# A change to a kernel

A Trainium2 kernel in raw Bass. Each change is traced through the code before it is run; then its result is given, and at the end why.

## The inputs

From the reference program:

~~~python
D_MODEL = 1024
BATCH = 1
SEQ = 1024
DEPTH = 1
GRID_W = 64
CTX_LEN = 256
D_MIX = D_MODEL
F_WIDTH = D_MIX // 4
N_FGROUPS = 4
FGROUP_DIM = F_WIDTH // N_FGROUPS
SSD_WIDTH = D_MIX - F_WIDTH
SSD_HEAD_DIM = 64
SSD_HEADS = SSD_WIDTH // SSD_HEAD_DIM
SSD_GROUPS = 4
HEADS_PER_GROUP = SSD_HEADS // SSD_GROUPS
D_STATE = 128
BC_WIDTH = SSD_GROUPS * D_STATE
CONV_DIM = SSD_WIDTH + 2 * BC_WIDTH
D_CONV = 7
CHUNK = 128
XBC_OFF = F_WIDTH + SSD_WIDTH
IN_WIDTH = XBC_OFF + CONV_DIM + 2 * SSD_HEADS
D_FF = -(-8 * D_MODEL // (3 * 256)) * 256
N_MOD = 6
EPS = 1e-6
DEPTH_2 = 2
N_MIXERS = 2
N_ATTN_LAYERS = (DEPTH_2 + 1) // 2
N_POOL_LAYERS = DEPTH_2 // 2
N_HEADS = 16
QK_NOPE_DIM = 64
QK_ROPE_DIM = 32
V_HEAD_DIM = 64
Q_LORA_RANK = 256
KV_LORA_RANK = 128
ROPE_THETA = 10000.0
Q_BLOCK = 128
POOL_WINDOWS = (2, 4, 8, 16)
N_POOL_GROUPS = 4
POOL_GROUP_DIM = D_MODEL // N_POOL_GROUPS
N_EXPERT_GROUPS = 8
EXPERTS_PER_GROUP = 8
TOP_K_IN_GROUP = 2
D_EXPERT = 256
LN_EPS = 1e-5
def setup_inputs(seed=0):
    out = dict(first_inputs(seed))
    for name, value in second_inputs(seed + 1).items():
        if name != "x":
            out[name + "_2"] = value
    return out
def setup_inputs(seed=0):
    import zlib
    import numpy as np
    out = dict(_drawn_inputs(seed))
    spreads = {}
    factors = {'ctx': 3.363,
     'b_ada': 2.746,
     'conv_b': 6.462,
     'd_skip': 7.714,
     'mla_q_norm_2': 8.0,
     'mla_kv_norm_2': 8.0,
     'pool_b_2': 3.255,
     'moe_b_grp_2': 21.82,
     'moe_b_exp_2': 24.087}
    for name, (base, spread) in spreads.items():
        noise = np.random.default_rng([zlib.crc32(name.encode()), seed]).standard_normal(out[name].shape)
        drawn = base * np.exp(spread * noise) if base else spread * noise
        out[name] = __import__('jax').numpy.asarray(drawn.astype(out[name].dtype))
    for name, factor in factors.items():
        out[name] = (out[name] * factor).astype(out[name].dtype)
    return out
~~~

## The kernel

This version passes the check below. Parts that the changes do not touch are left out, as marked.

~~~python
from contextlib import ExitStack
import numpy as np
import concourse.bass as bass
from concourse import mybir
F32 = mybir.dt.float32
F32R = mybir.dt.float32r
I32 = mybir.dt.int32
U32 = mybir.dt.uint32
BF16 = mybir.dt.bfloat16
ALU = mybir.AluOpType
ACT = mybir.ActivationFunctionType
AX = mybir.AxisListType
ds = bass.ds
P = 128
L = 1024
D = 1024
LC = 256
NT = L // P
NTC = LC // P
KD = D // P
NMOD = 6
FW = 256
SW = 768
HD = 64
NH = 12
NG = 4
HPG = NH // NG
CONV = 1792
# ... lines 29 to 31 left out
ROW = 64
DT0 = FW + SW + CONV
INW = DT0 + 2 * NH
DFF = 2816
KF = DFF // P
# ... lines 37 to 41 left out
QL, KVL, RD = 256, 128, 32
# ... lines 43 to 50 left out
C_ID, C_UP, C_LO, C_SUP, C_NEG, C_IOTA, C_TOK, C_CB, C_SB, C_FREQ = 0, 128, 256, 384, 512, 640, 768, 784, 912, 1040
# ... lines 52 to 56 left out
def constant_table():
# ... lines 58 to 69 left out
    for g in range(2):
        s = slice(64 * g, 64 * g + 64)
        t[s, C_CB + 64 * g:C_CB + 64 * g + 64] = np.cos(a) / 256
        t[s, C_SB + 64 * g:C_SB + 64 * g + 64] = -np.sin(a) / 256
    t[:, C_FREQ:C_FREQ + 16] = (10000.0 ** (-np.arange(0, 32, 2, dtype=np.float32) / np.float32(32))).astype(np.float32)
    t[:, C_POOL:C_POOL + 16] = 1.0 / (np.arange(16) + 1)
    t[:, C_THR:C_THR + 8] = P * (np.arange(8) + 1)
    return t
def dft_table():
    n = np.arange(L)
    a = 2 * np.pi * (np.outer(n, n) % L) / L
# ... lines 81 to 104 stand in the diff
        with nc.Block() as block:
            @block.sync
            def _(sp):
                sp.dma_start(K.cst[:, :], A["consts"]).then_inc(small, 16)
                at = 0
                for name, n in vecs:
                    v = A[name]
# ... lines 112 to 159 stand in the diff
                    act.drain()
                act.wait_ge(var, 1)
                act.activation(rs[:, :], ss[:, :], ACT.Sqrt).then_inc(root, 1)
                act.wait_ge(inv, 1)
                for t in range(NTT):
# ... lines 165 to 199 stand in the diff
              for t in range(0, n, 4) for k in range(KD)]
    NBK = 4
    with ExitStack() as ctx:
        ss = sums if sums is not None else ctx.enter_context(nc.sbuf_tensor(tag + "_ss", [P, n_tiles], F32))
        rs = ctx.enter_context(nc.sbuf_tensor(tag + "_rs", [P, n_tiles], F32))
        junk = ctx.enter_context(nc.sbuf_tensor(tag + "_junk", [P, D], F32))
        sq, var, root, inv, scaled = (K.sem(tag + n) for n in ("_sq", "_var", "_root", "_inv", "_scaled"))
        full = [ctx.enter_context(nc.sbuf_tensor(f"{tag}_full{i}", [P, 512], F32)) for i in range(4)] if split else None
        stored, s_full, s_hi, s_lo = (K.sem(tag + n) for n in ("_stored", "_full", "_hi", "_lo"))
        tr, ev_v, ev_a = K.sem(tag + "_tr"), K.sem(tag + "_ev_v"), K.sem(tag + "_ev_a")
        def bank(g):
            return K.ps[g % NBK]
        with nc.Block() as block:
            @block.sync
            def _(sp):
                if ahead:
                    ahead(sp)
                if store is not None:
                    sp.dma_start(store.rearrange("(t p) n -> p t n", p=P), src[:, 0:NT, :]).then_inc(stored, 16)
                    sp.wait_ge(stored, 16)
            @block.scalar
            def _(act):
                if src is not None:
                    for t in range(n_tiles if sums is None else 0):
                        act.activation(junk[:, :], src[:, t, :], ACT.Square, accum_out=ss[:, t:t + 1]).then_inc(sq, 1)
# ... lines 225 to 227 left out
                for g, (k, t0, t, n, dst, A_, B_) in enumerate(groups):
                    if split:
                        act.wait_ge(tr, g + 1)
                        if g >= 4:
                            act.wait_ge(s_lo, g - 3)
                        act.activation(full[g % 4][:, :], bank(g), ACT.Identity, scale=A_[:, k:k + 1], bias=B_[:, k:k + 1]).then_inc(s_full, 1)
                    elif g % 2 == 1:
                        act.wait_ge(tr, g + 1)
# ... lines 236 to 238 left out
            def _(dve):
                if src is not None:
# ... lines 241 to 246 left out
                    for t in range(n_tiles):
                        dve.tensor_scalar(norm[:, t, :], src[:, t, :], rs[:, t:t + 1], None, ALU.mult).then_inc(scaled, 1)
                for g, (k, t0, t, n, dst, A_, B_) in enumerate(groups):
                    if split:
                        dve.wait_ge(s_hi, g + 1)
                        cols = slice(t * P, (t + n) * P)
                        dve.tensor_tensor(split[1][:, k, cols], full[g % 4][:, :], split[0][:, k, cols].bitcast(F32), ALU.subtract).then_inc(s_lo, 1)
                    elif g % 2 == 0:
                        dve.wait_ge(tr, g + 1)
# ... lines 256 to 264 left out
            def _(pe):
                for g, (k, t0, t, n, dst, A_, B_) in enumerate(groups):
# ... lines 267 to 270 left out
                    if src is not None:
                        pe.wait_ge(scaled, t0 + t + n)
                    for j in range(n):
                        last = pe.transpose(bank(g)[:, j * P:(j + 1) * P], norm[:, t0 + t + j, k * P:(k + 1) * P],
                                            K.cst[:, C_ID:C_ID + P])
                    last.then_inc(tr, 1)
def projection_weights(K):
# ... lines 278 to 288 stand in the diff
    sp.dma_start(K.wu, w_dram[:, :, 0:FW]).then_inc(K.u_in, 16)
def projections(nc, K, A):
# ... lines 291 to 297 stand in the diff
        def sb(n, s, d=F32):
            return ctx.enter_context(nc.sbuf_tensor("pj_" + n, s, d))
        wbuf = sb("w", [P, 2, KD, P])
        cw = sb("cw", [P, NCV, TAPS])
        cb = K.cols[:, COL_CB:COL_CB + NCV]
        RW = ROW + 2 * HALF
        pad = [sb(f"pad{s}", [P, L // ROW, RW]) for s in range(2)]
        padc = [sb(f"padc{s}", [P, LC + 2 * HALF]) for s in range(2)]
        acc = [sb(f"acc{s}", [P, L // ROW, ROW]) for s in range(2)]
# ... lines 307 to 318 stand in the diff
                sp.dma_start(cw[:, :, :], A["conv_w"][0].rearrange("(m p) t -> p m t", p=P)).then_inc(s_in, 16)
# ... lines 320 to 325 stand in the diff
                        sp.dma_start(wbuf[:, s], w_dram[:, :, ds(FW + SW + (i + base) * 2 * P + s * P, P)]).then_inc(w_in[s], 16)
                with sp.Fori(0, NCTX) as i:
                    pair(i, 0)
                with sp.Fori(0, NCV // 2 - NCTX) as i:
                    pair(i, NCTX)
            @block.tensor
            def _(pe):
                for s in range(2):
                    pe.sem_inc(mm[s], 1)
                pe.wait_ge(K.dt_in, 16)
                for t in range(NT + NTC):
                    h = HT[:, :, t * P:(t + 1) * P] if t < NT else HTc[:, :, (t - NT) * P:(t - NT + 1) * P]
                    for k in range(KD):
                        last = pe.matmul(ps[6][:, t * 24:(t + 1) * 24], h[:, k, :], wdt[:, k, :], start=k == 0, stop=k == KD - 1)
                last.then_inc(dt_mm, 1)
                pe.wait_ge(z_in, 32)
                for t in range(NT):
                    if t >= 2:
                        pe.wait_ge(z_ev, t - 1)
                    for h, n in ((0, 512), (1, 256)):
                        for k in range(KD):
# ... lines 347 to 352 stand in the diff
                    for h in range(2):
                        for k in range(KD):
# ... lines 355 to 360 stand in the diff
                        pe.wait_ge(v_ev, t - 1)
                    for m in range(2):
                        last = pe.matmul(ps[4 + t % 2][:, m * 256:(m + 1) * 256], uT[:, m, t * P:(t + 1) * P],
                                         K.cst[:, C_CB:C_CB + 256], start=True, stop=True)
                    last.then_inc(v_mm, 1)
                def pair(i, base, with_ctx):
                    for s in range(2):
                        pe.wait_ge(w_in[s], (i + base + 1) * 16)
                        pe.wait_ge(padded[s], i + base + 1)
                        for h in range(2):
                            for k in range(KD):
                                last = pe.matmul(ps[3 * s + h][:, :], wbuf[:, s, k, :], HT[:, k, h * 512:(h + 1) * 512],
                                                 start=k == 0, stop=k == KD - 1)
                        if with_ctx:
                            for k in range(KD):
                                last = pe.matmul(ps[3 * s + 2][:, 0:LC], wbuf[:, s, k, :], HTc[:, k, :],
                                                 start=k == 0, stop=k == KD - 1)
                        last.then_inc(mm[s], 1)
# ... lines 379 to 383 left out
            def _(act):
                for t in range(NT):
                    act.wait_ge(z_mm, t + 1)
                    act.activation(ZT[:, t, 0:512], ps[2 * (t % 2)][:, :], ACT.Silu)
                    act.activation(ZT[:, t, 512:768], ps[2 * (t % 2) + 1][:, 0:256], ACT.Silu).then_inc(z_ev, 1)
                for n in range(4):
                    act.wait_ge(u_mm, n + 1)
                    act.activation(uT[:, n // 2, (n % 2) * 512:(n % 2) * 512 + 512], ps[n][:, :], ACT.Copy).then_inc(u_ev, 1)
                for t in range(NT):
                    act.wait_ge(v_mm, t + 1)
                    act.activation(V[:, t, :], ps[4 + t % 2][:, :], ACT.Copy).then_inc(v_ev, 1)
                act.wait_ge(zero, 1)
                act.wait_ge(v_ev, NT)
                for s in range(2):
                    act.sem_inc(padded[s], 1)
                def pair(i, base, with_ctx):
                    for s in range(2):
                        act.wait_ge(mm[s], i + base + 2)
# ... lines 402 to 410 left out
                        last = act.activation(XF[:, ds(m, 1), :], acc[s][:, :, :].rearrange("p (o r) n -> p o (r n)", o=1), ACT.Silu)
                        if with_ctx:
                            last = act.activation(XFc[:, ds(m, 1), :], accc[s][:, :].rearrange("p (o n) -> p o n", o=1), ACT.Silu)
                        last.then_inc(silud[s], 1)
                with act.Fori(0, NCTX) as i:
                    pair(i, 0, True)
                with act.Fori(0, NCV // 2 - NCTX) as i:
                    pair(i, NCTX, False)
            @block.gpsimd
            def _(pool):
# ... lines 421 to 433 stand in the diff
                def pair(i, base, with_ctx):
                    for s in range(2):
                        m = (i + base) * 2 + s
                        dve.wait_ge(padded[s], i + base + 2)
                        dve.wait_ge(silud[s], i + base + 1)
                        for tap in range(TAPS):
                            w = cw[:, ds(m, 1), tap]
                            if tap == 0:
                                last = dve.tensor_scalar(acc[s][:, :, :], pad[s][:, :, 0:ROW], w, cb[:, ds(m, 1)], ALU.mult, ALU.add)
                                if with_ctx:
                                    last = dve.tensor_scalar(accc[s][:, :], padc[s][:, 0:LC], w, cb[:, ds(m, 1)], ALU.mult, ALU.add)
                            else:
                                last = dve.scalar_tensor_tensor(out=acc[s][:, :, :], in0=pad[s][:, :, tap:tap + ROW], scalar=w,
                                                         in1=acc[s][:, :, :], op0=ALU.mult, op1=ALU.add)
# ... lines 448 to 457 left out
def ssd(nc, K, A):
    XF, XFc, TOK, ps, cst = K.XF, K.XFc, K.TOK, K.ps, K.cst
    Y = XF[:, 0:6, :].rearrange("p a b -> p (a b)").rearrange("p (t n) -> p t n", n=SW)
    K.Y = Y
    ident = cst[:, C_ID:C_ID + P]
    xfc = XFc[:, :, :].rearrange("p a b -> p (a b)")
    NTT = NT + NTC
# ... lines 465 to 471 left out
    with ExitStack() as ctx:
        def sb(n, s, d=F32):
            return ctx.enter_context(nc.sbuf_tensor("sd_" + n, s, d))
        dt, dA, cs, ecs, W, Eend = (sb(n, [P, NTT, 24]) for n in ("dt", "dA", "cs", "ecs", "W", "Eend"))
# ... lines 476 to 493 left out
        with nc.Block() as block:
            @block.tensor
            def _(pe):
                def to_tokens(n):
# ... lines 498 to 503 left out
                    last.then_inc(tr, 1)
# ... lines 505 to 698 left out
def mixer_output(nc, K, A):
    Y, ZT, V, HT, X, ps = K.Y, K.ZT, K.V, K.HT, K.X, K.ps
    ident = K.cst[:, C_ID:C_ID + P]
    wo = K.XF[:, 6:14, :]
    NJ = SW // P
    with ExitStack() as ctx:
        def sb(n, s, d=F32):
            return ctx.enter_context(nc.sbuf_tensor("mo_" + n, s, d))
# ... lines 707 to 711 left out
        x_in = [K.sem(f"mo_x{s}") for s in range(2)]
        (wo_in, four, gat, sq, sqd, rt, inv, nrm, tr, eva, evv, f_ev, mm, cpy, sq2, var2, rt2, fin, addd) = (K.sem("mo_" + n) for n in (
            "woin", "four", "gat", "sq", "sqd", "rt", "inv", "nrm", "tr", "eva", "evv", "fev", "mm", "cpy", "sq2", "var2", "rt2", "fin", "addd"))
# ... lines 715 to 817 left out
def load_gate_up(sp, A, w_raw, w_in, i, s, free=None):
    for j, name in enumerate(("w_gate", "w_up")):
        if free:
            free(j)
        src = A[name][0].rearrange("(k p) n -> p k n", p=P)
        sp.dma_start(w_raw[j][:, :, :], src[:, :, ds(i * 2 * P + s * P, P)]).then_inc(w_in[j], 16)
def gate_up(nc, K, A, HH, HL, w_raw, w_in, mid, d_raw, d_in):
    ps = K.ps
    UNITS = 2 * KF
    wd_dram = A["w_down"][0].rearrange("(f p) n -> p f n", p=P)
    with ExitStack() as ctx:
        def sb(n, s, d=F32):
            return ctx.enter_context(nc.sbuf_tensor("gu_" + n, s, d))
        w_hi = [sb(f"hi{j}", [P, KD, P], F32R) for j in range(2)]
        w_lo = [sb(f"lo{j}", [P, KD, P], F32R) for j in range(2)]
        u_hi, u_lo, u_mm = (K.sem("gu_" + n) for n in ("uhi", "ulo", "umm"))
# ... lines 834 to 910 left out
def down(nc, K, A, mid, d_raw, d_in):
    ps, X = K.ps, K.X
    GRP, HALFL = 4, 512
    wd_dram = A["w_down"][0].rearrange("(f p) n -> p f n", p=P)
    with ExitStack() as ctx:
        def sb(n, s, d=F32):
            return ctx.enter_context(nc.sbuf_tensor("dn_" + n, s, d))
# ... lines 918 to 924 left out
        prod, d_hi, d_lo, x_in, sq, var, rt, inv, fin, scl = (K.sem("dn_" + n) for n in (
            "prod", "dhi", "dlo", "xin", "sq", "var", "rt", "inv", "fin", "scl"))
        def steps(eng, body, q, first, last):
            def one(f, i, s):
# ... lines 929 to 938 left out
        with nc.Block() as block:
            @block.sync
            def _(sp):
                sp.dma_start(X, K.xrow.rearrange("(t p) n -> p t n", p=P)).then_inc(x_in, 16)
                def load(q, f, n, slot, occ):
                    sp.wait_ge(d_lo, n + (-3))
                    sp.dma_start(d_raw[slot], wd_dram[:, ds(f, 1), :]).then_inc(d_in[slot], 16)
# ... lines 946 to 948 left out
            def _(pe):
                pe.sem_inc(prod, 4)
                def product(q, f, n, slot, occ):
                    first, last = isinstance(f, int) and f == 0, isinstance(f, int) and f == KF - 1
# ... lines 953 to 964 left out
            def _(act):
                def split(q, f, n, slot, occ):
# ... lines 967 to 969 left out
                    act.activation(mh[slot][:, :, :], mid[:, ds(f, 1), q * HALFL:(q + 1) * HALFL], ACT.Copy).then_inc(d_hi, 1)
                def square_sums(q):
                    act.wait_ge(prod, KF * (q + 1) + 4)
                    for t in range(q * GRP, (q + 1) * GRP):
# ... lines 974 to 976 left out
                        act.sem_inc(sq, 1)
# ... lines 978 to 985 left out
            def _(dve):
                def split(q, f, n, slot, occ):
                    dve.wait_ge(d_hi, n + 1)
                    dve.tensor_tensor(dl[slot][:, :], d_raw[slot][:, 0, :], dh[slot][:, :].bitcast(F32), ALU.subtract)
                    dve.tensor_tensor(ml[slot][:, :, :], mid[:, ds(f, 1), q * HALFL:(q + 1) * HALFL], mh[slot][:, :, :].bitcast(F32), ALU.subtract).then_inc(d_lo, 1)
# ... lines 991 to 1011 left out
            def _(pool):
                pool.wait_ge(x_in, 16)
# ... lines 1014 to 1016 left out
def first_block(nc, K, A, lasting):
    with ExitStack() as ctx, ExitStack() as x_ctx, ExitStack() as h_ctx, ExitStack() as mid_ctx:
        def right(stack, n, s, d=F32):
            return stack.enter_context(nc.sbuf_tensor(n, s, d, side="right"))
        K.x_ss = right(ctx, "x_ss", [P, NT])
        K.G1, K.G2 = right(ctx, "G1", [P, D]), right(ctx, "G2", [P, D])
        xreg = right(x_ctx, "x1", [P, 10 * D])
        K.XC = xreg[:, :].rearrange("p (t n) -> p t n", n=D)
        K.X = K.XC[:, 0:NT, :]
        K.ZT = xreg[:, 0:NT * SW].rearrange("p (t n) -> p t n", n=SW)
        K.V = xreg[:, NT * SW:NT * SW + NT * 512].rearrange("p (t n) -> p t n", n=512)
        hreg = right(h_ctx, "h1", [P, 10 * D])
# ... lines 1029 to 1044 stand in the diff
        with ExitStack() as h_split:
            HH, HL = (h_split.enter_context(nc.sbuf_tensor(n, [P, KD, L], F32R)) for n in ("h_hi", "h_lo"))
            w_raw = [h_split.enter_context(nc.sbuf_tensor(f"gu_raw{j}", [P, KD, P], F32)) for j in range(2)]
            w_in = [K.sem(f"gu_w{j}") for j in range(2)]
            with nc.sbuf_tensor("ffn_norm", [P, NT, D], F32) as xn:
                rms_to_feature_major(nc, K, "ffn", K.X, xn, [(0, NT, None, K.A2, K.B2)], store=K.xrow, split=(HH, HL), sums=K.x_ss,
                                     ahead=lambda sp: load_gate_up(sp, A, w_raw, w_in, 0, 0))
            x_ctx.close()
            mid = right(mid_ctx, "mid", [P, KF, L])
# ... lines 1054 to 1056 left out
        K.X = lasting.enter_context(nc.sbuf_tensor("x2", [P, NT, D], F32))[:, :, :]
        down(nc, K, A, mid, d_raw, d_in)
def layer_norm(nc, K, A, tag, i, j, store, transpose=True, combine=False, router=None):
    X, HT, ps = K.X, K.HT, K.ps
    NR = 8 + NE
    with ExitStack() as ctx:
        def sb(n, s, d=F32):
            return ctx.enter_context(nc.sbuf_tensor(tag + n, s, d))
# ... lines 1065 to 1071 left out
        gb_in, var, root, rstd, normed, scaled, bd, stored, tr, ev, g0, used, wr_in, lg = (K.sem(tag + n) for n in (
            "gb_in", "var", "root", "rstd", "normed", "scaled", "bd", "stored", "tr", "ev", "g0", "used", "wr_in", "lg"))
        y_in = [K.sem(tag + f"y_in{s}") for s in range(NY)]
        with nc.Block() as block:
            @block.sync
            def _(sp):
                if combine:
                    src = K.yrow.rearrange("(t p c) n -> t p c n", p=P, c=2)
                    for t in range(NY):
                        sp.dma_start(y[:, t], src[t]).then_inc(y_in[t], 16)
                sp.dma_start(g[:, :], A["ln_g_2"][i, j:j + 1, :].to_broadcast([P, D])).then_inc(gb_in, 16)
                sp.dma_start(b[:, :], A["ln_b_2"][i, j:j + 1, :].to_broadcast([P, D])).then_inc(gb_in, 16)
# ... lines 1084 to 1086 left out
                for t in range(NT):
                    if combine and t + NY < NT:
                        sp.wait_ge(used, t + 1)
                        sp.dma_start(y[:, t % NY], src[t + NY]).then_inc(y_in[t % NY], 16)
# ... lines 1091 to 1138 left out
            def _(act):
                def copy_turned(t):
                    for h in range(2):
                        n = 2 * t + h
                        act.wait_ge(tr, n + 1)
                        act.activation(HT[:, 4 * h:4 * h + 4, t * P:(t + 1) * P], ps[n % 4][:, :].rearrange("p (k q) -> p k q", q=P), ACT.Copy).then_inc(ev, 1)
# ... lines 1145 to 1184 left out
def latents(nc, K, A):
    X, HT, ps, cst = K.X, K.HT, K.ps, K.cst
    ident = cst[:, C_ID:C_ID + P]
# ... lines 1188 to 1190 left out
    with ExitStack() as ctx:
        def sb(n, s, d=F32):
            return ctx.enter_context(nc.sbuf_tensor("la_" + n, s, d))
# ... lines 1194 to 1202 left out
        (w_in, p_in, pr, tr0, ev0, mm, ev, sq, var, rt, rc, nm, rope, sins, tr, eva, evv, vmm, ve, one) = (K.sem("la_" + n) for n in (
            "w_in", "p_in", "pr", "tr0", "ev0", "mm", "ev", "sq", "var", "rt", "rc", "nm", "rope", "sins", "tr", "eva", "evv", "vmm", "ve", "one"))
        src = [(lat, 0), (lat, P), (lat, QL), (KR, 0), (T3, 0)]
        with nc.Block() as block:
# ... lines 1207 to 1248 left out
            def _(act):
# ... lines 1250 to 1267 left out
                for n in range(0, 10, 2):
                    act.wait_ge(tr, n + 1)
                    f = n // 2
                    if f < 3:
                        dst = K.CQ[:, f, 0:512] if f < 2 else K.CKV[:, 0:512]
# ... lines 1273 to 1285 left out
            def _(dve):
# ... lines 1287 to 1335 left out
                for n in range(1, 10, 2):
                    dve.wait_ge(tr, n + 1)
                    f = n // 2
                    if f < 3:
                        dst = K.CQ[:, f, 512:1024] if f < 2 else K.CKV[:, 512:1024]
# ... lines 1341 to 1346 left out
def attention(nc, K, A):
    ps, cst = K.ps, K.cst
    ident = cst[:, C_ID:C_ID + P]
    OT = K.HT
    cT = [2, 4, 6, 8, 9, 10, 11, 12]
    with ExitStack() as ctx:
        def sb(n, s, d=F32):
            return ctx.enter_context(nc.sbuf_tensor("at_" + n, s, d))
# ... lines 1355 to 1357 left out
        zero = sb("zero", [P, 2, 16])
# ... lines 1359 to 1362 left out
        mxc, nmx, sums, rs = (sb(n, [P, NT]) for n in ("mxc", "nmx", "sums", "rs"))
        w_in = [K.sem(f"at_w{s}") for s in range(2)]
# ... lines 1365 to 1536 left out
def attention_output(nc, K, A):
    O, X, ps = K.HT, K.X, K.ps
    OF = K.VV
    with ExitStack() as ctx:
        tr, ev, mm, done = (K.sem("ao_" + n) for n in ("tr", "ev", "mm", "done"))
# ... lines 1542 to 1574 left out
def mla(nc, K, A):
    with ExitStack() as ctx:
        def sb(n, s, d=F32):
            return ctx.enter_context(nc.sbuf_tensor("mla_" + n, s, d))
        K.CQ, K.CKV, K.KT, K.CS = sb("CQ", [P, 2, L]), sb("CKV", [P, L]), sb("KT", [P, L]), sb("CS", [P, L])
        K.VV = sb("VV", [P, NT, D])
        K.wo_in = K.sem("mla_wo_in")
        with nc.sbuf_tensor("mla_WKV", [P, AH, P], F32) as K.WKV:
            latents(nc, K, A)
        K.WO = sb("WO", [P, KD, D])
        attention(nc, K, A)
        attention_output(nc, K, A)
def expert_weights(sp, K, A, layer, e, slot, sem):
    for j, name in enumerate(("moe_w1_2", "moe_w3_2")):
        src = A[name][layer][ds(e, 1)].rearrange("e (k p) n -> p (e k) n", p=P)
        sp.dma_start(K.W13[slot][:, :, j, :], src).then_inc(sem, 16)
    src = A["moe_w2_2"][layer][ds(e, 1)].rearrange("e (k p) n -> p (e k) n", p=P)
# ... lines 1592 to 1594 left out
def routing(nc, K, A, layer, tag):
    ps, cst = K.ps, K.cst
    NR = 8 + NE
    with ExitStack() as ctx:
        def sb(n, s, d=F32):
            return ctx.enter_context(nc.sbuf_tensor(tag + n, s, d))
        br = sb("br", [P, NR])
# ... lines 1602 to 1611 left out
        one, before = sb("one", [P, P], BF16), sb("before", [P, P], BF16)
# ... lines 1613 to 1618 left out
        w_in, sub, exd, a_ok, rmm, oh_ok, tmm, ones_ok, vi = (K.sem(tag + n) for n in (
            "w_in", "sub", "exd", "a_ok", "rmm", "oh_ok", "tmm", "ones", "vi"))
# ... lines 1621 to 1771 left out
def experts(nc, K, A, layer, tag, first, count, w_in, w_base):
    ps, cst = K.ps, K.cst
    ident = cst[:, C_ID:C_ID + P]
# ... lines 1775 to 1790 left out
        def wait(eng, sem, b, n, least=0):
# ... lines 1792 to 1945 left out
def moe(nc, K, A, layer):
    with ExitStack() as ctx:
        def sb(n, s, d=F32):
            return ctx.enter_context(nc.sbuf_tensor(f"moe{layer}_" + n, s, d))
        K.W13 = [sb(f"W13_{s}", [P, KD, 2, DE]) for s in range(4)]
        K.W2 = [sb(f"W2_{s}", [P, 2, D]) for s in range(4)]
# ... lines 1952 to 1957 left out
def pool_mixer(nc, K, A):
    HT, X, ps, cst = K.HT, K.X, K.ps, K.cst
    with ExitStack() as ctx:
        def sb(n, s, d=F32):
            return ctx.enter_context(nc.sbuf_tensor("pm_" + n, s, d))
# ... lines 1963 to 1967 left out
        w_in, pooled, mm, biased, scaled, done = (K.sem("pm_" + n) for n in ("w_in", "pooled", "mm", "biased", "scaled", "done"))
        with nc.Block() as block:
# ... lines 1970 to 1976 left out
            def _(dve):
                for g, win in enumerate(WINS):
                    src = HT[:, 2 * g:2 * g + 2, :]
                    x, sh, n = src, 1, 0
                    while sh < win:
                        dst = bufs[n % 2]
# ... lines 1983 to 2024 left out
def second_block(nc, K, A, lasting):
    K.yrow = nc.dram_tensor("yrow", [2 * L, D], F32).ap()
    K.ew_in = [K.sem(f"ew_in{s}", lasting=True) for s in range(4)]
    K.ew_base = 0
    K.clear()
    K.hreg = lasting.enter_context(nc.sbuf_tensor("hreg", [P, 9 * D], F32))[:, :]
    K.HT = K.hreg[:, 0:KD * L].rearrange("p (k t) -> p k t", t=L)
    with ExitStack() as ctx:
        def sb(n, s, d=F32):
            return ctx.enter_context(nc.sbuf_tensor(n, s, d))
        K.GT = sb("GT", [P, 2, NT])
        K.EO = sb("EO", [P, OVER + 1], I32)
        K.SIDX, K.GIDX = sb("SIDX", [P, NB], I32), sb("GIDX", [P, NB], I32)
# ... lines 2038 to 2050 left out
def semaphore_pool(nc):
    held = []
    def sem(name, lasting=False):
        s = nc.alloc_semaphore(name=name)
        if not lasting:
            held.append(s)
        return s
    def clear():
        nc.clear_and_free_semaphores(held[:])
        nc.all_engine_barrier()
        held.clear()
    return sem, clear
def build(nc, A):
    with ExitStack() as ctx:
        def sb(n, s, d=F32):
            return ctx.enter_context(nc.sbuf_tensor(n, s, d))
        K = Memory()
        K.sem, K.clear = semaphore_pool(nc)
        K.psum = ctx.enter_context(nc.psum_tensor("psum", [P, 8, 512], F32))
        K.ps = [K.psum[:, i, :] for i in range(8)]
        K.cst = sb("cst", [P, C_W])
        K.cols = sb("cols", [P, NCOL])
        K.A1, K.B1, K.A1c, K.B1c, K.A2, K.B2 = (sb(n, [P, KD]) for n in ("A1", "B1", "A1c", "B1c", "A2", "B2"))
        K.xrow = nc.dram_tensor("xrow", [L, D], F32).ap()
# ... lines 2075 to 2085 left out
    arrays, A = {}, {}
# ... lines 2087 to 2090 left out
        A[name] = nc.dram_tensor(f"in_{name}", a.shape, mybir.dt.from_np(a.dtype), kind="ExternalInput").ap()
# ... lines 2092 to 2096 left out
~~~

## The check

Each version is built for the chip and then run in the instruction-level simulator with its race detector on. The run must end, and the outputs must be finite and agree with the reference within bounds. A version can fail by a data race, a semaphore race, a deadlock, NaN or inf, wrong values, a read of memory that it has not written, or a refusal by the build. The simulator fills memory that was never written with NaN and refuses most reads of bytes that still belong to an earlier tile.

## Change 1, to the kernel above

~~~diff
--- before.py
+++ after.py
@@ -81,24 +81,21 @@
     return np.stack([np.cos(a), np.sin(a)], 1).astype(np.float32)
 def modulation(nc, K, A):
     NTT = NT + NTC
-    NCH, W, NBUF = NMOD * D // 512, 512, 3
     with ExitStack() as ctx:
         def sb(n, s, d=F32):
             return ctx.enter_context(nc.sbuf_tensor("ada_" + n, s, d))
-        wbuf = sb("w", [P, NBUF, KD, W])
+        more = sb("w", [P, 3, 4 * 512])
+        slabs = [K.hraw[:, i * 2048:(i + 1) * 2048] for i in range(5)] + [more[:, i, :] for i in range(3)]
         rows = sb("rows", [NCOL, P])
-        mod = sb("mod", [2, NMOD * D])
-        bada = sb("bada", [2, NMOD * D])
-        cT = sb("cT", [P, 16])
-        modT = sb("modT", [P, 48, 2])
+        mod = sb("mod", [P, 512])
+        bada = sb("bada", [P, 512])
+        modT = sb("modT", [P, 16, 2])
         small, rows_t, cols_ok, silu_ok = K.sem("small_in"), K.sem("rows_t"), K.sem("cols_ok"), K.sem("silu_ok")
-        w_in = [K.sem(f"ada_w{i}") for i in range(NBUF)]
-        mm, ev = K.sem("ada_mm"), K.sem("ada_ev")
-        tr, br, ok = K.sem("ada_tr"), K.sem("ada_br"), K.sem("ada_ok")
+        w_in = [K.sem(f"ada_w{k}") for k in range(KD)]
+        mm, ev, tr, ok = K.sem("ada_mm"), K.sem("ada_ev"), K.sem("ada_tr"), K.sem("ada_ok")
         ss, rs, junk = sb("ss", [P, NTT]), sb("rs", [P, NTT]), sb("junk", [P, D])
         x_in = [K.sem(f"ada_x{t}") for t in range(NTT)]
         sq, var, root, inv = (K.sem("ada_" + n) for n in ("sq", "var", "root", "inv"))
-        w_dram = A["w_ada"][0].rearrange("(k p) n -> p k n", p=P)
         vecs = [("c", 8), ("c_ctx", 8), ("g_pre_mix", 8), ("g_pre_ffn", 8), ("g_ssd", 6),
                 ("mla_q_norm_2", 2), ("mla_kv_norm_2", 1), ("conv_b", NCV)]
         ident = K.cst[:, C_ID:C_ID + P]
@@ -112,48 +109,38 @@
                     flat = v if len(v.shape) == 1 else v.rearrange("a n -> (a n)")
                     sp.dma_start(rows[at:at + n, :], flat.rearrange("(a p) -> a p", p=P)).then_inc(small, 16)
                     at += n
-                for r in range(2):
-                    sp.dma_start(bada[r:r + 1, :], A["b_ada"]).then_inc(small, 16)
-                sp.dma_start(K.G1[:, :], A["g_post_mix"].to_broadcast([P, D])).then_inc(small, 16)
-                sp.dma_start(K.G2[:, :], A["g_post_ffn"].to_broadcast([P, D])).then_inc(small, 16)
-                def chunks(i):
-                    for s in range(NBUF):
-                        sp.wait_ge(mm, i * NBUF + s + 1)
-                        sp.dma_start(wbuf[:, s], w_dram[:, :, ds((i * NBUF + s) * W, W)]).then_inc(w_in[s], 16)
-                def tokens(first, last):
-                    for t in range(first, last):
-                        src = A["x"][0, t * P:(t + 1) * P, :] if t < NT else A["ctx"][0, (t - NT) * P:(t - NT + 1) * P, :]
-                        sp.dma_start(K.XC[:, t, :], src).then_inc(x_in[t], 16)
-                chunks(0)
-                tokens(0, 3)
-                chunks(1)
-                tokens(3, NTT)
-                with sp.Fori(2, NCH // NBUF) as i:
-                    chunks(i)
+                for j in range(4):
+                    for v in range(2):
+                        sp.dma_start(bada[32 * j + v:32 * j + v + 1, :], A["b_ada"][:, j * 512:(j + 1) * 512]).then_inc(small, 16)
+                for t in range(NTT):
+                    src = A["x"][0, t * P:(t + 1) * P, :] if t < NT else A["ctx"][0, (t - NT) * P:(t - NT + 1) * P, :]
+                    sp.dma_start(K.XC[:, t, :], src).then_inc(x_in[t], 16)
+                for k in range(KD):
+                    sp.dma_start(slabs[k], A["w_ada"][0][k * P:(k + 1) * P, 0:2048]).then_inc(w_in[k], 16)
+                load_projection_weights(sp, K, A)
+                sp.dma_start(K.G1[:, :], A["g_post_mix"].to_broadcast([P, D])).then_inc(K.g_in, 16)
+                sp.dma_start(K.G2[:, :], A["g_post_ffn"].to_broadcast([P, D])).then_inc(K.g_in, 16)
             @block.tensor
             def _(pe):
-                pe.sem_inc(mm, NBUF)
-                pe.wait_ge(small, 16 * (len(vecs) + 5))
+                pe.wait_ge(small, 16 * (len(vecs) + 9))
                 pe.transpose(K.ps[7][:, 0:NCOL], rows[:, :], ident[0:NCOL, 0:NCOL]).then_inc(rows_t, 1)
                 pe.wait_ge(silu_ok, 1)
-                with pe.Fori(0, NCH // NBUF) as i:
-                    for s in range(NBUF):
-                        pe.wait_ge(w_in[s], 16 * (i + 1))
-                        pe.wait_ge(ev, i * NBUF + s + 1)
-                        for k in range(KD):
-                            last = pe.matmul(K.ps[s][0:2, :], cT[:, k:16:8], wbuf[:, s, k, :], start=k == 0, stop=k == KD - 1)
-                        last.then_inc(mm, 1)
-                pe.wait_ge(ev, NCH + NBUF)
-                for j in range(48):
-                    last = pe.transpose(K.ps[4][:, 2 * j:2 * j + 2], mod[:, j * P:(j + 1) * P], ident[0:2, 0:2])
+                for k in range(KD):
+                    pe.wait_ge(w_in[k], 16)
+                    for j in range(4):
+                        last = pe.matmul(K.ps[0][32 * j:32 * j + 2, :], K.cT[:, k:16:8], slabs[k][:, j * 512:(j + 1) * 512],
+                                         start=k == 0, stop=k == KD - 1)
+                last.then_inc(mm, 1)
+                pe.wait_ge(ev, 1)
+                for q in range(16):
+                    j, i = q // 4, q % 4
+                    last = pe.transpose(K.ps[4][:, 2 * q:2 * q + 2], mod[32 * j:32 * j + 2, i * P:(i + 1) * P],
+                                        ident[32 * j:32 * j + 2, 32 * j:32 * j + 2])
                 last.then_inc(tr, 1)
-                for n, (bank, src) in enumerate(((5, 2 * D), (6, 2 * D + 512), (7, 5 * D), (3, 5 * D + 512))):
-                    last = pe.matmul(K.ps[bank][:, :], K.cst[0:1, C_UP:C_UP + P], mod[0:1, src:src + 512], start=True, stop=True)
-                last.then_inc(br, 1)
             @block.scalar
             def _(act):
                 act.wait_ge(cols_ok, 1)
-                act.activation(cT[:, :], K.cols[:, 0:16], ACT.Silu).then_inc(silu_ok, 1)
+                act.activation(K.cT[:, :], K.cols[:, 0:16], ACT.Silu).then_inc(silu_ok, 1)
                 for t in range(NTT):
                     act.wait_ge(x_in[t], 16)
                     act.activation(junk[:, :], K.XC[:, t, :], ACT.Square, accum_out=ss[:, t:t + 1]).then_inc(sq, 1)
@@ -165,35 +152,25 @@
                     act.activation(K.XC[:, t, :], K.XC[:, t, :], ACT.Identity, scale=rs[:, t:t + 1], bias=0.0)
             @block.vector
             def _(dve):
-                dve.sem_inc(ev, NBUF)
                 dve.wait_ge(rows_t, 1)
                 dve.tensor_copy(K.cols[:, :], K.ps[7][:, 0:NCOL]).then_inc(cols_ok, 1)
-                def chunks(i):
-                    for s in range(NBUF):
-                        dve.wait_ge(mm, i * NBUF + s + 1 + NBUF)
-                        at = ds((i * NBUF + s) * 512, 512)
-                        dve.tensor_tensor(mod[:, at], K.ps[s][0:2, :], bada[:, at], ALU.add).then_inc(ev, 1)
-                chunks(0)
-                chunks(1)
-                chunks(2)
                 dve.wait_ge(sq, NTT)
                 dve.tensor_scalar(ss[:, :], ss[:, :], 1.0 / D, EPS, ALU.mult, ALU.add).then_inc(var, 1)
                 dve.wait_ge(root, 1)
                 dve.reciprocal(rs[:, :], rs[:, :]).then_inc(inv, 1)
-                for i in range(3, NCH // NBUF):
-                    chunks(i)
+                dve.wait_ge(mm, 1)
+                for j in range(4):
+                    r = slice(32 * j, 32 * j + 2)
+                    last = dve.tensor_tensor(mod[r, :], K.ps[0][r, :], bada[r, :], ALU.add)
+                last.then_inc(ev, 1)
                 dve.wait_ge(tr, 1)
-                dve.tensor_copy(modT[:, :, :], K.ps[4][:, 0:96].rearrange("p (j v) -> p j v", v=2)).then_inc(ok, 1)
+                dve.tensor_copy(modT[:, :, :], K.ps[4][:, 0:32].rearrange("p (j v) -> p j v", v=2)).then_inc(ok, 1)
                 dve.wait_ge(ok, 1)
-                for dst, j, v, g in ((K.A1, 8, 0, 16), (K.A1c, 8, 1, 16), (K.A2, 32, 0, 24)):
-                    dve.scalar_tensor_tensor(out=dst[:, :], in0=modT[:, j:j + 8, v], scalar=1.0, in1=K.cols[:, g:g + 8],
+                for dst, v in ((K.A1, 0), (K.A1c, 1)):
+                    dve.scalar_tensor_tensor(out=dst[:, :], in0=modT[:, 8:16, v], scalar=1.0, in1=K.cols[:, 16:24],
                                              op0=ALU.add, op1=ALU.mult)
-                for dst, j, v in ((K.B1, 0, 0), (K.B1c, 0, 1), (K.B2, 24, 0)):
-                    dve.tensor_copy(dst[:, :], modT[:, j:j + 8, v])
-                dve.wait_ge(br, 1)
-                for G, banks in ((K.G1, (5, 6)), (K.G2, (7, 3))):
-                    for h, b in enumerate(banks):
-                        dve.tensor_tensor(G[:, h * 512:(h + 1) * 512], K.ps[b][:, :], G[:, h * 512:(h + 1) * 512], ALU.mult)
+                for dst, v in ((K.B1, 0), (K.B1c, 1)):
+                    dve.tensor_copy(dst[:, :], modT[:, 0:8, v])
 def rms_to_feature_major(nc, K, tag, src, norm, jobs, store=None, split=None, ahead=None, sums=None):
     n_tiles = sum(j[1] for j in jobs)
     groups = [(k, t0, t, min(4, n - t), dst, A_, B_) for t0, n, dst, A_, B_ in jobs
@@ -278,11 +255,11 @@
     flat = K.XF[:, :, :].rearrange("p a b -> p (a b)")
     K.wz = flat[:, 0:6 * L].rearrange("p (k n) -> p k n", k=KD)
     K.wu = flat[:, 6 * L:8 * L].rearrange("p (k n) -> p k n", k=KD)
-    K.wdt = flat[:, 10 * L:10 * L + KD * 24].rearrange("p (k n) -> p k n", k=KD)
-    K.z_in, K.u_in, K.dt_in = (K.sem("pj_" + n) for n in ("z_in", "u_in", "dt_in"))
+    K.late = [flat[:, 10 * L:12 * L], flat[:, 12 * L:14 * L]]
+    K.z_in, K.u_in, K.dt_in, K.g_in = (K.sem("pj_" + n) for n in ("z_in", "u_in", "dt_in", "g_in"))
 def load_projection_weights(sp, K, A):
     w_dram = A["w_in"][0].rearrange("(k p) n -> p k n", p=P)
-    sp.dma_start(K.wdt, w_dram[:, :, DT0:INW]).then_inc(K.dt_in, 16)
+    sp.dma_start(K.wdt[:, :, :], w_dram[:, :, DT0:INW]).then_inc(K.dt_in, 16)
     for h in range(2):
         ks = slice(4 * h, 4 * h + 4)
         sp.dma_start(K.wz[:, ks, :], w_dram[:, ks, FW:FW + SW]).then_inc(K.z_in, 16)
@@ -291,7 +268,7 @@
     w_dram = A["w_in"][0].rearrange("(k p) n -> p k n", p=P)
     XF, XFc, HT, HTc, ZT, V = K.XF, K.XFc, K.HT, K.HTc, K.ZT, K.V
     ps = K.ps
-    wz, wu, wdt = K.wz, K.wu, K.wdt
+    wz, wu, wdt = K.wz, K.wu, K.wdt[:, :, :]
     uT = XF[:, 8:10, :]
     NCTX = 5
     with ExitStack() as ctx:
@@ -307,12 +284,18 @@
         accc = [sb(f"accc{s}", [P, LC]) for s in range(2)]
         z_in, u_in, s_in = K.z_in, K.u_in, K.sem("pj_s_in")
         w_in = [K.sem(f"pj_w{s}") for s in range(2)]
-        dt_mm, z_mm, z_ev, u_mm, u_ev, v_mm, v_ev = (K.sem("pj_" + n) for n in ("dtmm", "zmm", "zev", "umm", "uev", "vmm", "vev"))
+        dt_mm, dt_ok, z_mm, z_ev, u_mm, u_ev, v_mm, v_ev = (K.sem("pj_" + n) for n in ("dtmm", "dtok", "zmm", "zev", "umm", "uev", "vmm", "vev"))
         mm = [K.sem(f"pj_mm{s}") for s in range(2)]
         padded = [K.sem(f"pj_padded{s}") for s in range(2)]
         convd = [K.sem(f"pj_conv{s}") for s in range(2)]
         silud = [K.sem(f"pj_silu{s}") for s in range(2)]
         zero = K.sem("pj_zero")
+        mod, bada = (acc[s][:, :, :].rearrange("p r n -> p (r n)") for s in range(2))
+        b_in, l_mm, l_ev, l_tr, l_br, l_bv = (K.sem("pj_l" + n) for n in ("bin", "mm", "ev", "tr", "br", "bv"))
+        l_in = [K.sem(f"pj_lin{s}") for s in range(2)]
+        modT, l_ok, one = sb("modT", [P, 16]), K.sem("pj_lok"), sb("one", [P, P])
+        ident = K.cst[:, C_ID:C_ID + P]
+        GATES = [(K.G1, 0, 1, 0, 6), (K.G1, 1, 1, 1, 7), (K.G2, 0, 2, 2, 6), (K.G2, 1, 2, 3, 7)]
         with nc.Block() as block:
             @block.sync
             def _(sp):
@@ -320,6 +303,15 @@
                 sp.dma_start(K.dtb[:, :], A["dt_bias"].rearrange("a d n -> a (d n)").to_broadcast([P, 24])).then_inc(s_in, 16)
                 sp.dma_start(K.alog[:, :], A["a_log"].rearrange("a d n -> a (d n)").to_broadcast([P, 24])).then_inc(s_in, 16)
                 sp.dma_start(K.dskip[:, :], A["d_skip"].to_broadcast([P, NH])).then_inc(s_in, 16)
+                for j in range(4):
+                    for r in range(2):
+                        at = 2048 * (r + 1) + 512 * j
+                        sp.dma_start(bada[32 * j:32 * j + 1, r * 512:(r + 1) * 512], A["b_ada"][:, at:at + 512]).then_inc(b_in, 16)
+                for n in range(2 * KD):
+                    r, k = n // KD, n % KD
+                    if n >= 2:
+                        sp.wait_ge(l_mm, n - 1)
+                    sp.dma_start(K.late[n % 2], A["w_ada"][0][k * P:(k + 1) * P, 2048 * (r + 1):2048 * (r + 2)]).then_inc(l_in[n % 2], 16)
                 def pair(i, base):
                     for s in range(2):
                         sp.wait_ge(mm[s], i + base + 1)
@@ -347,6 +339,15 @@
                             last = pe.matmul(ps[2 * (t % 2) + h][:, 0:n], HT[:, k, t * P:(t + 1) * P],
                                              wz[:, k, h * 512:h * 512 + n], start=k == 0, stop=k == KD - 1)
                     last.then_inc(z_mm, 1)
+                    if t == 4:
+                        pe.wait_ge(dt_ok, 1)
+                    for n in (2 * t, 2 * t + 1):
+                        r, k = n // KD, n % KD
+                        pe.wait_ge(l_in[n % 2], 16 * (n // 2 + 1))
+                        for j in range(4):
+                            last = pe.matmul(ps[7 - r][32 * j:32 * j + 1, :], K.cT[:, k:k + 1], K.late[n % 2][:, j * 512:(j + 1) * 512],
+                                             start=k == 0, stop=k == KD - 1)
+                        last.then_inc(l_mm, 1)
                 pe.wait_ge(u_in, 16)
                 pe.wait_ge(z_ev, NT)
                 for m in range(2):
@@ -355,6 +356,19 @@
                             last = pe.matmul(ps[2 * m + h][:, :], wu[:, k, m * P:(m + 1) * P], HT[:, k, h * 512:(h + 1) * 512],
                                              start=k == 0, stop=k == KD - 1)
                         last.then_inc(u_mm, 1)
+                pe.wait_ge(l_ev, 8)
+                for q in range(16):
+                    r, j, i = q // 8, (q // 4 + 2) % 4, q % 4
+                    last = pe.transpose(ps[4][:, q:q + 1], mod[32 * j:32 * j + 1, r * 512 + i * P:r * 512 + (i + 1) * P],
+                                        ident[32 * j:32 * j + 1, 32 * j:32 * j + 1])
+                last.then_inc(l_tr, 1)
+                pe.wait_ge(zero, 1)
+                for n, (G, h, r, j, bank) in enumerate(GATES):
+                    if n >= 2:
+                        pe.wait_ge(l_bv, n - 1)
+                    pe.matmul(ps[bank][:, :], one[32 * j:32 * j + 1, :], mod[32 * j:32 * j + 1, (r - 1) * 512:r * 512],
+                              start=True, stop=True).then_inc(l_br, 1)
+                pe.wait_ge(l_ok, 1)
                 pe.wait_ge(u_ev, 4)
                 for t in range(NT):
                     if t >= 2:
@@ -421,13 +435,29 @@
                 for s in range(2):
                     pool.memset(pad[s][:, :, :], 0.0)
                     last = pool.memset(padc[s][:, :], 0.0)
+                pool.memset(one[:, :], 1.0)
                 pool.drain()
                 pool.sem_inc(zero, 1)
             @block.vector
             def _(dve):
                 dve.wait_ge(s_in, 16 * 4)
                 dve.wait_ge(dt_mm, 1)
-                dve.tensor_copy(K.dtr[:, :, :], ps[6][:, 0:240].rearrange("p (t n) -> p t n", n=24))
+                dve.tensor_copy(K.dtr[:, :, :], ps[6][:, 0:240].rearrange("p (t n) -> p t n", n=24)).then_inc(dt_ok, 1)
+                dve.wait_ge(b_in, 16 * 8)
+                for r in range(2):
+                    dve.wait_ge(l_mm, KD * (r + 1))
+                    for j in range(4):
+                        q, cols = slice(32 * j, 32 * j + 1), slice(r * 512, (r + 1) * 512)
+                        dve.tensor_tensor(mod[q, cols], ps[7 - r][q, :], bada[q, cols], ALU.add).then_inc(l_ev, 1)
+                dve.wait_ge(l_tr, 1)
+                dve.tensor_copy(modT[:, :], ps[4][:, 0:16]).then_inc(l_ok, 1)
+                dve.wait_ge(l_ok, 1)
+                dve.tensor_copy(K.B2[:, :], modT[:, 0:8])
+                dve.scalar_tensor_tensor(out=K.A2[:, :], in0=modT[:, 8:16], scalar=1.0, in1=K.cols[:, 24:32], op0=ALU.add, op1=ALU.mult)
+                dve.wait_ge(K.g_in, 32)
+                for n, (G, h, r, j, bank) in enumerate(GATES):
+                    dve.wait_ge(l_br, n + 1)
+                    dve.tensor_tensor(G[:, h * 512:(h + 1) * 512], ps[bank][:, :], G[:, h * 512:(h + 1) * 512], ALU.mult).then_inc(l_bv, 1)
                 for s in range(2):
                     dve.sem_inc(convd[s], 1)
                     dve.sem_inc(silud[s], 1)
@@ -1029,16 +1059,18 @@
         K.HT = hreg[:, 0:KD * L].rearrange("p (k t) -> p k t", t=L)
         K.HTc = hreg[:, KD * L:KD * L + KD * LC].rearrange("p (k t) -> p k t", t=LC)
         K.TOK = hreg[:, :].rearrange("p (t n) -> p t n", n=SW + 512)
-        modulation(nc, K, A)
+        K.hraw = hreg[:, :]
         with ExitStack() as ssd_ctx:
             def sb2(n, s, d=F32):
                 return ssd_ctx.enter_context(nc.sbuf_tensor(n, s, d))
             K.XF, K.XFc = sb2("XF", [P, NCV, L]), sb2("XFc", [P, 10, LC])
             K.dtr, K.dtb, K.alog, K.dskip = sb2("dtr", [P, NT + NTC, 24]), sb2("dtb", [P, 24]), sb2("alog", [P, 24]), sb2("dskip", [P, NH])
+            K.wdt, K.cT = sb2("wdt", [P, KD, 24]), sb2("cT", [P, 16])
             projection_weights(K)
-            rms_to_feature_major(nc, K, "pre", None, K.XC, [(0, NT, K.HT, K.A1, K.B1), (NT, NTC, K.HTc, K.A1c, K.B1c)],
-                                 ahead=lambda sp: load_projection_weights(sp, K, A))
+            modulation(nc, K, A)
+            rms_to_feature_major(nc, K, "pre", None, K.XC, [(0, NT, K.HT, K.A1, K.B1), (NT, NTC, K.HTc, K.A1c, K.B1c)])
             projections(nc, K, A)
+            K.clear()
             ssd(nc, K, A)
             mixer_output(nc, K, A)
         h_ctx.close()
~~~

### Trace

1. Hunks in order.
 - `modulation`, setup: `wbuf` goes. Eight `slabs` of 2048 floats come, five in `K.hraw` and three in `more`. `mod` and `bada` become [P,512], `modT` [P,16,2]; `w_in` has eight semaphores; `br` goes.
 - sync: eight bias DMAs on `small`, ten token loads, eight slab loads, projection weights, then G1/G2 on `K.g_in`.
 - tensor: matmuls into bank 0 at partitions 32j, 16 transposes into bank 4.
 - scalar: `K.cT` replaces `cT`. vector: one evacuation, then A1, A1c, B1, B1c only.
 - `projection_weights`: `K.wdt` leaves XF; `K.late` takes XF 10L..14L; `K.g_in` is new.
 - `projections`: columns 2048..6143 of w_ada run through `K.late` into banks 7 and 6; transposes into bank 4; gates in banks 6 and 7; A2, B2, G1, G2 finished there. `mod`, `bada` alias `acc`.
 - `first_block`: XF and the others are allocated before modulation; `ahead` goes; `K.clear()` follows projections.

2. Count on `small`: one table, eight vectors and 4*2 biases give 17 DMAs. `pe.wait_ge(small, 16 * (len(vecs) + 9))` is 16*17. It matches. DVE reads `bada` after `mm`, which PE raises after that wait, so the biases have landed.

3. Slabs. `K.hraw` is 10*1024 = 10240 floats and five slabs end at 10240. Slab k waits for its own `w_in[k]` at 16. HT and HTc overwrite the slabs only in the next Block, after PE raised `mm` and DVE consumed it. XC is another region (`x1`), so normalising it in place touches no slab.

4. Modulation matmuls. Stationary `K.cT[:, k:16:8]` is [128,2], moving is [128,512], output [2,512] at partitions 0, 32, 64, 96 of bank 0. Do four interleaved groups clear each other's bits? The Trainium skill, PSUM page, gives the zero region as bank by written quadrant; each j has its own quadrant, so `start=k == 0` clears only its own. DVE waits for `mm`, raised by the last matmul, and matmuls complete in program order.

5. Transposes: q=0 reads row pair 0, columns 0..127; q=7 has j=1, i=3, columns 896..1023; q=15 has j=3, i=3, ending at 2047. So q*128 is the global column and `modT[:, 8:16, v]` is the scale, `0:8` the shift, as formerly. The ident block on the diagonal at 32j is a 2x2 identity. All 32 columns of bank 4 are written before DVE reads them. Rows of `mod` never written are not read.
 Do q=3 (row tile 0) and q=4 (row tile 32) collide in bank 4? The Trainium skill's PSUM page warns that TensorE writes from different row tiles into one bank and quadrant may collide, with wrong sums at small column counts. No wait stands between them. These are 2-row operands starting at 0, 32, 64, 96, so the hazard is real on silicon if they overlap in time. The data themselves are disjoint columns, and both are on one engine's queue. It stays open as a possible conflict, dependent on the checker modelling row tiles.

6. Space in modulation, in KiB: right side 40+40+8 and x_ss; XF 56, XFc 10, small arrays about 2; `more` 24, `junk` 4, mod and bada 4, rows 0.5; constants about 5. The total is near 194, under about 208. Projections drop `more` and use roughly 30 of their own. `wdt` and `cT` also last through ssd and mixer_output, adding 832 bytes there; those totals cannot be formed from the printed lines.

7. Weights loaded early. wz and wu lie in XF 0..8L, wdt in its own tensor; neither overlaps an `ada_` or `pre_` tensor, as XF stays allocated. PE waits `dt_in` 16, `z_in` 32, `u_in` 16. G1 and G2 DMAs are awaited by `dve.wait_ge(K.g_in, 32)` before the multiplies.

8. Late stream. n=0,1 load at once. n=2 waits `l_mm` >= 1, which is slab 0 consumed; n=8 waits 7, slab 6 consumed; n=15 waits 14, slab 13 consumed. PE waits `l_in[n % 2]` at 16*(n//2+1): n=2 gives 32, n=15 gives 128, eight DMAs each. No two DMAs on one `l_in` are in flight together, since the reuse wait follows PE's wait on the earlier one.
 uT is XF 8L..10L and late begins at 10L. ACT writes XF planes 10..13 only in `pair`, after PE's pair matmuls, later in PE order than every late read.

9. Banks 6 and 7. n 0..7 has r=0, bank 7; n 8..15 has r=1, bank 6. dt occupies bank 6 columns 0..239 until DVE copies it. t=4 has n=8, and `pe.wait_ge(dt_ok, 1)` precedes it. DVE evacuates bank 7 after `l_mm` 8 while PE writes bank 6, z banks 0..3: no shared bank. For r=1 it waits 16. Gates start after `l_ev` 8, so both banks are drained. n=2 waits `l_bv` 1, n=3 waits 2, matching bank alternation 6,7,6,7.

10. Indices. Late transposes: q 0..7 use r=0 and j=2,3, giving 3072..4095, the old B2 at chunk 24. q 8..15 use r=1 and j=0,1, giving 4096..5119, the old A2 at chunk 32. Gates: `(r-1)*512` with r=1, j=0,1 is 2048..3071 for G1; r=2, j=2,3 is 4096+1024 onward, 5120..6143 for G2. These equal 2D and 5D. `one` is memset by Pool before its drain and `zero`, which PE awaits. Bank 4 again takes transposes from four row tiles, as in step 5; the V product into bank 4 waits for `l_ok`.

11. Aliasing with `acc`. DMA writes `bada` first, awaited by `b_in` 128 for eight DMAs. DVE's first convolution write to acc[0] comes after `l_br` 4 and `l_tr`, so every PE read of `mod` is done. Bias reads are done too: DVE's adds raise `l_ev`, PE waits for 8 of them before it raises `l_tr`, and DVE waits for `l_tr`. Act reads acc only in pair. Pool's printed writes go to pad, padc and one.

12. Cycle check. PE at t=0 needs z_in and l_in, both issued unconditionally. DVE needs `s_in` 64 (four DMAs before the late ones) and dt_mm, then gives dt_ok. SP's late waits need only PE. PE after u needs DVE's l_ev, whose needs are l_mm 16 and b_in. DVE then needs l_tr and l_br, PE needs l_ok and l_bv, in alternating order without a loop. ACT's v_mm wait comes after PE's u work. No cycle.

13. `K.clear()` after projections. All DMA increments on held semaphores are awaited inside the blocks: modulation's small, x_in and w_in, then dt_in, z_in, u_in, g_in, b_in, l_in, s_in and the pair loads. The Block has ended, and a barrier follows the clear. K.A2 and K.B2 are read first in the ffn norm, well after.

14. Weighing. Counts, indices, banks and reuse agree. The riskiest new access is the late bank 6 accumulation over dt, closed by `pe.wait_ge(dt_ok, 1)`. What remains is the row-tile sharing of bank 4, possible rather than certain and with disjoint columns, plus the 832 unseen bytes in ssd. The forecast is a pass, with a bank conflict as the leading alternative.

Verdict before the run: it passes the check (chance of passing: 77 in 100).

### Result

The version failed with a data race.

~~~text
PsumBankConflict: PSUM bank conflict (core 0): PE WRITE(psum) and the earlier PE WRITE(psum) both use PSUM bank 4, partitions 0-31, and nothing orders them: the earlier instruction is PE instruction #37 and engine PE is only synchronized with PE instructions through #33. PSUM collision: two Tensor Engine matmuls from different row tiles (stationary operands at SBUF partitions 0 and 32, tiling mode 32x128) write the same PSUM bank quadrant (partitions 0-127 and 0-127) without ordering. The PE array runs different row tiles of one tiling mode concurrently; on trn2 this is NRT error 1004 (PSUM_COLLISION) at 4 or more fp32 columns per matmul and silently wrong sums at 1-2 columns.
Prior Instruction I-142 :  PE Matmult out=[dt.float32@psum_set+2054:[[4096, 128], [1, 2]]] in=[dt.float32@cst_set:[[1080, 2], [1, 2]], dt.float32@ada_mod_set+384:[[512, 2], [1, 128]]] start_tensor_calc=True stop_tensor_calc=True is_transpose=True tile_size=(32, 128) tile_position=(0, 0) 
Current Instruction I-143 :  PE Matmult out=[dt.float32@psum_set+2056:[[4096, 128], [1, 2]]] in=[dt.float32@cst_set+34592:[[1080, 2], [1, 2]], dt.float32@ada_mod_set+16384:[[512, 2], [1, 128]]] start_tensor_calc=True stop_tensor_calc=True is_transpose=True tile_size=(32, 128) tile_position=(32, 0) 
~~~

## Trying a fix

Step 5 found this: I-142 is q=3 (row tile 0) and I-143 is q=4 (row tile 32), both writing bank 4 unordered. Step 10's late transposes repeat it. In these two loops, with all outputs in bank 4, each change of row tile needs completion first; PE waits supply it without extra banks.

~~~diff
--- before.py
+++ after.py
@@ -135,7 +135,10 @@
                 for q in range(16):
                     j, i = q // 4, q % 4
+                    if i == 0 and j > 0:
+                        pe.wait_ge(tr, j)
                     last = pe.transpose(K.ps[4][:, 2 * q:2 * q + 2], mod[32 * j:32 * j + 2, i * P:(i + 1) * P],
                                         ident[32 * j:32 * j + 2, 32 * j:32 * j + 2])
-                last.then_inc(tr, 1)
+                    if i == 3:
+                        last.then_inc(tr, 1)
             @block.scalar
             def _(act):
@@ -164,5 +167,5 @@
                     last = dve.tensor_tensor(mod[r, :], K.ps[0][r, :], bada[r, :], ALU.add)
                 last.then_inc(ev, 1)
-                dve.wait_ge(tr, 1)
+                dve.wait_ge(tr, 4)
                 dve.tensor_copy(modT[:, :, :], K.ps[4][:, 0:32].rearrange("p (j v) -> p j v", v=2)).then_inc(ok, 1)
                 dve.wait_ge(ok, 1)
@@ -360,7 +363,10 @@
                 for q in range(16):
                     r, j, i = q // 8, (q // 4 + 2) % 4, q % 4
+                    if i == 0 and q > 0:
+                        pe.wait_ge(l_tr, q // 4)
                     last = pe.transpose(ps[4][:, q:q + 1], mod[32 * j:32 * j + 1, r * 512 + i * P:r * 512 + (i + 1) * P],
                                         ident[32 * j:32 * j + 1, 32 * j:32 * j + 1])
-                last.then_inc(l_tr, 1)
+                    if i == 3:
+                        last.then_inc(l_tr, 1)
                 pe.wait_ge(zero, 1)
                 for n, (G, h, r, j, bank) in enumerate(GATES):
@@ -450,5 +456,5 @@
                         q, cols = slice(32 * j, 32 * j + 1), slice(r * 512, (r + 1) * 512)
                         dve.tensor_tensor(mod[q, cols], ps[7 - r][q, :], bada[q, cols], ALU.add).then_inc(l_ev, 1)
-                dve.wait_ge(l_tr, 1)
+                dve.wait_ge(l_tr, 4)
                 dve.tensor_copy(modT[:, :], ps[4][:, 0:16]).then_inc(l_ok, 1)
                 dve.wait_ge(l_ok, 1)
~~~

Each group of four transposes raises its count once, and the next row tile waits for counts 1, 2 and 3, so no two row tiles are in flight in bank 4. DVE waits for 4 in both places, so it reads only when all groups are done, and the waits close no cycle. The gates already alternate banks 6 and 7 behind l_bv. The remaining risk is a second fault later in the rewritten projections, which the first run never reached. Chance of passing: 80 in 100.

The patched version passed the check.

The run confirms that the completion waits between row tiles close the race and that no second fault shows in the simulator; the patched version was not run on a chip. The patch cures the fault. It gives up the overlap of transposes from different row tiles, which separate banks would allow. The late transposes never ran without their waits, so that hunk is not proven by itself.

## Why change 1 failed

The deciding rule stands in both the message and the Trainium skill's PSUM page: software must order TensorE writes from different row tiles of one tiling mode into one bank and quadrant. Disjoint columns do not help.

The earlier kernel transposed only rows 0 to 1 of `mod` with `ident[0:2, 0:2]`, so its transposes into bank 4 all used one row tile.

A chip would likely be harmed too: for row tiles in one bank and quadrant the page measured silently wrong sums at 1-2 columns, and these write 2.

The trace in hindsight. Step 5 named the right two transposes and cited the right warning. It then left the matter as "a possible conflict, dependent on the checker modelling row tiles" and leaned on "The data themselves are disjoint columns, and both are on one engine's queue." Neither is a defence: the rule concerns the bank, and queue order does not keep row tiles from running together.

Step 10 repeated the gap for the four row tiles of the late transposes. Step 14 said "possible rather than certain", though the loop is unrolled and the starts 0 and 32 are fixed, so the unordered pair is there every time the kernel is built. The patched version keeps bank 4 and adds the missing order. Among the counts that hold are the 17 DMAs on `small` in step 2, the `l_in` values in step 8 and the gate columns in step 10.

To carry over. When a change spreads small TensorE operands over start partitions 0, 32, 64 and 96, list the row tile and output bank of each matmul or transpose. Two row tiles of one tiling mode in the same bank and quadrant with no wait or explicit drain between them are a fault, even at disjoint columns on one queue.
